# A change to a kernel

A Trainium2 kernel in Tile. Each change is traced through the code before it is run; then its result is given, and at the end why.

## The inputs

From the reference program:

~~~python
D_MODEL = 1024
BATCH = 1
SEQ = 512
DEPTH = 2
GRID_W = 64
CTX_LEN = 256
N_MIXERS = 2
NORM_EPS = 1e-6
DN_QK_HEADS = 8
DN_V_HEADS = 16
DN_HEAD_K = 128
DN_HEAD_V = 128
DN_KEY_DIM = DN_QK_HEADS * DN_HEAD_K
DN_VAL_DIM = DN_V_HEADS * DN_HEAD_V
DN_CONV_DIM = 2 * DN_KEY_DIM + DN_VAL_DIM
DN_CONV_K = 5
DN_CHUNK = 64
DN_IN_DIM = DN_CONV_DIM + DN_VAL_DIM + 4 * DN_V_HEADS
DT_MIN = 0.001
DT_MAX = 0.1
ATT_Q_HEADS = 8
ATT_KV_HEADS = 2
ATT_HEAD_DIM = 128
ATT_Q_DIM = ATT_Q_HEADS * ATT_HEAD_DIM
ATT_KV_DIM = ATT_KV_HEADS * ATT_HEAD_DIM
ATT_IN_DIM = ATT_Q_DIM + 2 * ATT_KV_DIM + ATT_Q_DIM
ATT_BLOCK = 128
ROPE_THETA = 10000.0
N_DN_LAYERS = (DEPTH + N_MIXERS - 1) // N_MIXERS
N_ATT_LAYERS = DEPTH // N_MIXERS
kernel_name = 'hybrid_deltanet_gqa_dit'
F32 = jnp.float32
_drawn_inputs = setup_inputs
def setup_inputs(seed: int = 0) -> dict:
    key = jax.random.key(seed)
    ks = jax.random.split(key, 20)
    nrm = lambda k, shape, scale: jax.random.normal(k, shape, F32) * scale
    d = D_MODEL
    n_dn, n_att = N_DN_LAYERS, N_ATT_LAYERS
    a_log = jnp.log(jax.random.uniform(ks[8], (n_dn, 2, DN_V_HEADS), F32, 1.0, 16.0))
    dt = jnp.exp(jax.random.uniform(ks[9], (n_dn, 2, DN_V_HEADS), F32, math.log(DT_MIN), math.log(DT_MAX)))
    dt_bias = dt + jnp.log(-jnp.expm1(-dt))
    return {
        'x': nrm(ks[0], (BATCH, SEQ, d), 1.0),
        'c': nrm(ks[1], (BATCH, d), 1.0),
        'ctx': nrm(ks[2], (BATCH, CTX_LEN, d), 1.0),
        'c_ctx': nrm(ks[3], (d,), 1.0),
        'norm_g': 1.0 + nrm(ks[4], (DEPTH, d), 0.02),
        'ada_w': nrm(ks[5], (DEPTH, d, 3 * d), 0.5 * d ** -0.5),
        'ada_b': nrm(ks[6], (DEPTH, 3 * d), 0.02),
        'dn_w_in': nrm(ks[7], (n_dn, d, DN_IN_DIM), d ** -0.5),
        'dn_conv_w': nrm(ks[10], (n_dn, DN_CONV_K, DN_CONV_DIM), DN_CONV_K ** -0.5),
        'dn_a_log': a_log,
        'dn_dt_bias': dt_bias,
        'dn_o_norm_g': 1.0 + nrm(ks[11], (n_dn, DN_HEAD_V), 0.02),
        'dn_w_out': nrm(ks[12], (n_dn, DN_VAL_DIM, d), DN_VAL_DIM ** -0.5),
        'att_w_in': nrm(ks[13], (n_att, d, ATT_IN_DIM), d ** -0.5),
        'att_q_norm_g': 1.0 + nrm(ks[14], (n_att, ATT_HEAD_DIM), 0.02),
        'att_k_norm_g': 1.0 + nrm(ks[15], (n_att, ATT_HEAD_DIM), 0.02),
        'att_w_out': nrm(ks[16], (n_att, ATT_Q_DIM, d), ATT_Q_DIM ** -0.5),
        'final_norm_g': 1.0 + nrm(ks[17], (d,), 0.02),
    }
def setup_inputs(seed=0):
    import zlib
    import numpy as np
    out = dict(_drawn_inputs(seed))
    spreads = {}
    factors = {'ctx': 2.784,
     'c_ctx': 2.693,
     'norm_g': 8.0,
     'ada_b': 3.435,
     'dn_o_norm_g': 8.0,
     'att_q_norm_g': 8.0,
     'att_k_norm_g': 8.0,
     'final_norm_g': 2.874}
    for name, (base, spread) in spreads.items():
        noise = np.random.default_rng([zlib.crc32(name.encode()), seed]).standard_normal(out[name].shape)
        drawn = base * np.exp(spread * noise) if base else spread * noise
        out[name] = __import__('jax').numpy.asarray(drawn.astype(out[name].dtype))
    for name, factor in factors.items():
        out[name] = (out[name] * factor).astype(out[name].dtype)
    return out
~~~

## The kernel

This version passes the check below. Parts that the changes do not touch are left out, as marked.

~~~python
from contextlib import ExitStack
import numpy as np
import concourse.bass as bass
import concourse.tile as tile
from concourse import mybir
F32 = mybir.dt.float32
F32R = mybir.dt.float32r
I32 = mybir.dt.int32
AF = mybir.ActivationFunctionType
ALU = mybir.AluOpType
AX = mybir.AxisListType
PSUM = bass.MemoryType.PSUM
DRAM = bass.MemoryType.DRAM
P = 128
D = 1024
KT = 8
NLAT, NCTX = 512, 256
NTOK = NLAT + NCTX
NT = 6
QH, VH = 8, 16
EPS = 1e-6
# ... lines 22 to 58 left out
def pair_info(t):
    if t < 2:
        return t, 4, 0
    return t - 2, 8, NCTX
# ... lines 63 to 69 left out
def bcast(ap, axis, n):
    a = ap.unsqueeze(axis)
    shape = list(a.shape)
    shape[axis] = n
    return a.to_broadcast(shape)
def backbone(tc, a, out):
    nc = tc.nc
    V, S, G, T = nc.vector, nc.scalar, nc.gpsimd, nc.tensor
    dma = nc.sync.dma_start
# ... lines 79 to 106 left out
    gate_d = [dtile([P, 2, D], "gate_d0"), dtile([P, 1, D], "gate_d1")]
    au = [ctile([P, 2, 2, KT], f"au{i}") for i in range(2)]
# ... lines 109 to 120 left out
    upool = tc.tile_pool(name="upool", bufs=1, side="left")
    up = upool.__enter__()
    uh = up.tile([P, KT, NTOK], F32R, tag="uh", name="uh")
    ul = up.tile([P, KT, NTOK], F32R, tag="ul", name="ul")
    rcount = [0]
    def rsqrt(x, mul=None, add=True, room=None, E=None):
# ... lines 127 to 148 stand in the diff
            E.scalar_tensor_tensor(t, y, -0.5, y, ALU.mult, ALU.mult)
            E.tensor_tensor(t, t, x, ALU.mult)
            E.scalar_tensor_tensor(x if i == 2 else y, t, 1.5, y, ALU.add, ALU.mult)
    psA = tc.tile_pool(name="psA", bufs=2, space=PSUM)
    pa = psA.__enter__()
    apool = tc.tile_pool(name="apool", bufs=2, side="left")
    ap_ = apool.__enter__()
    sc = ap_.tile([P, KT, 32], F32, tag="sc", name="sc", bufs=1)
    def ada_part(pool, i, blocks, rows, nm):
        for x, nb in enumerate(blocks):
            ps = pa.tile([P, 512], F32, tag="gq", name=f"pa{i}_{nb}")
            for kh in range(2):
                w = pool.tile([P, 4, 512], F32, tag="aw", name=f"aw{i}_{nb}{kh}", bufs=5 if i == 0 and nb < 4 else 2)
                dma(w, a["ada_w"][i].rearrange("(p k) n -> p k n", k=KT)[:, kh * 4:kh * 4 + 4, nb * 512:(nb + 1) * 512])
                for g in range(4):
                    T.matmul(ps[32 * g:32 * g + 32, :], sc[:, kh * 4 + g, :], w[:, g, :], start=kh == 0, stop=kh == 1, tile_position=(0, 32 * g))
            S.copy(rows[:, x, :], ps)
    def ada_cols(i, rows, half):
# ... lines 167 to 173 left out
        V.tensor_tensor(au[i][:, :, :, ks], pcv, bcast(bb, 1, 2), ALU.add)
        V.scalar_tensor_tensor(au[i][:, :, 1, ks], au[i][:, :, 1, ks], 1.0, bcast(chv[:, 48 + 8 * i + half * 4:52 + 8 * i + half * 4], 1, 2), ALU.add, ALU.mult)
    def ada_gate(pool, i, hf):
# ... lines 177 to 180 left out
        for j in range(2 - i):
            ps = pa.tile([P, 512], F32, tag="gq", name=f"pg{i}_{j}{hf}")
# ... lines 183 to 185 left out
            dma(gate_d[i][:, j, hf * 512:(hf + 1) * 512], gt)
    def ada_late(pool):
        yield ada_gate(pool, 0, 0)
        yield ada_gate(pool, 0, 1)
        for half in range(2):
            rows = pool.tile([P, 2, 512], F32, tag="rows", name=f"rows1{half}", bufs=1)
            yield ada_part(pool, 1, (half,), rows[:, 0:1], "l")
            ada_part(pool, 1, (2 + half,), rows[:, 1:2], "l")
            yield ada_cols(1, rows, half)
        yield ada_gate(pool, 1, 0)
        yield ada_gate(pool, 1, 1)
    with tc.tile_pool(name="st", bufs=1, side="right") as st:
        cc = st.tile([P, 2, KT], F32, tag="cc", name="cc")
        th0 = st.tile([P, 2, KT], F32, tag="th", name="th")
        vr = st.tile([64, P], F32, tag="vr", name="vr")
        cr = st.tile([P, 2, P], F32, tag="cr", name="cr")
        dma(cc[:, 0], a["c"][0].rearrange("(p k) -> p k", k=KT))
        dma(cc[:, 1], a["c_ctx"].rearrange("(p k) -> p k", k=KT))
# ... lines 204 to 206 left out
        for t in range(NT):
            x_t = st.tile([P, D], F32, tag=f"x{t}", name=f"x{t}")
            src = a["ctx"][0, t * P:(t + 1) * P, :] if t < 2 else a["x"][0, (t - 2) * P:(t - 1) * P, :]
            dma(x_t, src)
            xn.append(x_t)
# ... lines 212 to 215 left out
        S.activation(th0, cc, AF.Tanh, scale=0.5)
# ... lines 217 to 219 left out
        pv = pa.tile([P, 512], F32, tag="tr", name="pv")
        T.transpose(pv[:, 0:64], vr, ident[0:64, 0:64])
        V.tensor_copy(chv, pv[:, 0:64])
        pv2 = pa.tile([P, 512], F32, tag="tr", name="pv2")
# ... lines 224 to 228 left out
        junk = st.tile([P, D], F32, tag="junk", name="junk")
        for t in range(NT):
            S.activation(junk, xn[t], AF.Square, accum_out=ssq[:, t:t + 1])
        rsqrt(ssq, 1.0 / D)
# ... lines 233 to 241 left out
                    ps = pa.tile([P, 512], F32, tag="tr", name=f"px{k}_{j}")
# ... lines 243 to 252 left out
    def load_w(src, c0, m, nm, E=V):
# ... lines 254 to 260 left out
    tails, at, done = [], [0, None], []
# ... lines 262 to 279 left out
    def conv_silu(ct, nm, E=V, pool=None, bufs=2, pairs=False):
# ... lines 281 to 284 left out
        for ps, c0, n in ((p5, NCTX, NLAT), (p2, 0, NCTX)):
# ... lines 286 to 290 left out
        for ps, c0, n in ((p5, NCTX, NLAT), (p2, 0, NCTX)):
# ... lines 292 to 306 left out
        for hf in range(2):
# ... lines 308 to 310 left out
        pt = [pa.tile([P, 4, P], F32, tag="tr", name=f"tr{i}_{nm}") for i in range(2)]
# ... lines 312 to 328 left out
    ptab = pa.tile([P, NT, 64], F32, tag="tr", name="ptab")
# ... lines 330 to 359 left out
    pg = pa.tile([P, 512], F32, tag="tr", name="pg")
# ... lines 361 to 370 left out
    for dst, src in ((egV, eg), (elV, el), (gcV, gc)):
        for hf in range(2):
# ... lines 373 to 375 left out
    pl = pa.tile([P, 512], F32, tag="tr", name="pl")
    for hf in range(2):
# ... lines 378 to 382 left out
    pr = pa.tile([P, 512], F32, tag="tr", name="pr")
# ... lines 384 to 395 left out
        for hf in range(2):
# ... lines 397 to 402 left out
    def token_sums(s, nm, pool=None):
        if pool:
            sq = pool.tile([P, NTOK], F32, tag="sq", name=f"sq_{nm}", bufs=2)
        else:
            sq = ap_.tile([P, NT, P], F32, tag="tok", name=f"sq_{nm}").rearrange("p t k -> p (t k)")
        S.activation(sq, s, AF.Square)
        ps = pa.tile([P, 512], F32, tag="gq", name=f"ss_{nm}")
# ... lines 410 to 417 left out
        ps = token_sums(s, f"k{hh}", pool=late)
        r = ap_.tile([P, NT], F32, tag="kss", name=f"kss{hh}")
        V.tensor_scalar(r, ps[:, 0:NT], EPS, None, ALU.add)
        rsqrt(r, add=False)
# ... lines 422 to 428 left out
            pb = pa.tile([P, 4, P], F32, tag="tr", name=f"kb{i}_{hh}")
# ... lines 430 to 437 left out
        ps = token_sums(s, f"q{hh}", pool)
# ... lines 439 to 441 left out
        for w, src in enumerate((k_d, q_d)):
# ... lines 443 to 450 left out
    for _ in rest:
# ... lines 452 to 467 left out
    def decay_rows(t, v, nm, exchanged, tag="df", bufs=2):
        df = tp.tile([P, VH, 64], F32, tag=tag, name=f"df{v}" + nm, bufs=bufs)
        n = 32 if exchanged else 64
        for r0 in range(0, P, n):
            hf = r0 // 64
            src = gc_d[v ^ hf, hf, r0 // 32 % 2 if exchanged else 0, t * VH:(t + 1) * VH].rearrange("r c -> (r c)")
# ... lines 474 to 478 left out
        S.activation(df, df, AF.Exp, scale=-1.0)
# ... lines 480 to 557 left out
    def t_solve(t0, st_):
        L = st_[t0][0]
        E = G
# ... lines 561 to 564 left out
        for j in range(31):
            n = 31 - j
            tmp = tp.tile([P, 512], F32, tag="tmp", name=f"tmp{j}_{t0}")
# ... lines 568 to 576 left out
        nm = f"_{t}"
# ... lines 578 to 593 left out
        S.activation(pn, pp, AF.Copy, scale=-1.0)
# ... lines 595 to 624 left out
        for g_ in gens:
            yield from g_
    def pieces():
# ... lines 628 to 635 left out
        yield from join(2, 3)
        yield from join(4, 5)
    def v_head(h):
        s = conv_silu(16 + h, f"v{h}")
        def tail():
            pt = to_tokens(s, f"v{h}")
            vt = ap_.tile([P, NT, P], F32, tag="tok", name=f"vt{h}")
            for i, t0, n in halves():
                S.copy(vt[:, t0:t0 + n, :], pt[i][:, :n, :])
            nc.scalar.dma_start(v_d[h // 4].rearrange("t p h d -> p t h d")[:, :, h % 4, :], vt)
        tails.append((at[0], tail))
    def z_head(h):
        wh, wl = split.pop(32 + h)
        p2, p5 = gemm_T(wh, wl, P, f"z{h}")
        s = ap_.tile([P, NTOK], F32, tag="sil", name=f"zs{h}")
        for ps, c0, n in ((p2, 0, NCTX), (p5, NCTX, NLAT)):
            e0 = S.activation(s[:, c0:c0 + n], ps[:, :n], AF.Tanh, scale=0.5)
            e1 = V.scalar_tensor_tensor(s[:, c0:c0 + n], s[:, c0:c0 + n], 1.0, ps[:, :n], ALU.add, ALU.mult)
        done.append((e0.ins, e1.ins))
# ... lines 655 to 661 left out
    for n_, (f_, h) in enumerate(heads):
        for g_, h_ in heads[n_:n_ + 3]:
            c_ = column[g_] + h_
            if (g_, h_) not in ahead:
                ahead.add((g_, h_))
                split_ahead(c_, f"{c_}", G if g_ is q_head else V)
        at[0] = n_
        f_(h)
        with tc.issue_after(split_at[0]), tc.issue_after(split_at[1]), tc.issue_after(at[1]), tc.issue_after(done[-2][0]), tc.issue_after(done[-2][1]):
            for _ in range({q_head: 1, z_head: 3, v_head: 2}[f_]):
                next(work, None)
    turn_tails(0)
    for _ in work:
        pass
    with tc.issue_after(done[-2][1]):
        rsqrt(rq.rearrange("p t h -> p (t h)"))
# ... lines 678 to 694 left out
    def scale_pieces(t0, n):
        c = n * VH
        f, o_, y, w = (x[:, t0:t0 + n].rearrange("p t h -> p (t h)") for x in (fo, oss, oy, ow))
        r_ = rq[:, t0:t0 + n].rearrange("p t h -> p (t h)")
        by2 = lambda x: x.rearrange("p (h r) -> p h r", r=2)
        sp = (yield)[:, 0:c]
        V.tensor_copy(sp, o_)
        V.tensor_tensor(by2(sp), by2(sp), bcast(r_, 2, 2), ALU.mult)
        V.tensor_copy(w, sp)
        sp = (yield)[:, 0:c]
        V.tensor_copy(sp, w)
        V.tensor_tensor(by2(sp), by2(sp), bcast(r_, 2, 2), ALU.mult)
        V.tensor_scalar(f, sp, 1.0 / (128.0 * 128.0), EPS, ALU.mult, ALU.add)
        sp = (yield)[:, 0:c]
        V.tensor_single_scalar(sp.bitcast(I32), f.bitcast(I32), 1, ALU.logical_shift_right)
        V.tensor_scalar(y.bitcast(I32), sp.bitcast(I32), -1.0, float(0x5F3759DF), ALU.mult, ALU.add)
        for i in range(3):
            sp = (yield)[:, 0:c]
            V.tensor_scalar(sp, y, -0.5, None, ALU.mult)
            V.tensor_tensor(w, sp, y, ALU.mult)
            sp = (yield)[:, 0:c]
            V.tensor_copy(sp, w)
            V.tensor_tensor(sp, sp, f, ALU.mult)
            V.scalar_tensor_tensor(y, sp, 1.5, y, ALU.add, ALU.mult)
        sp = (yield)[:, 0:c]
        V.tensor_scalar(sp, y, 128.0 ** -0.5, None, ALU.mult)
        V.tensor_tensor(by2(f), by2(sp), bcast(r_, 2, 2), ALU.mult)
        for t in range(t0, t0 + n):
            for q in range(4):
                if q % 2 == 0:
# ... lines 725 to 736 stand in the diff
        if shared:
            V.tensor_tensor(wl[:, c:], w[:, c:], wh[:, c:], ALU.subtract)
        weights[n] = wh, wl
    fw_c = tc.tile_pool(name="fw", bufs=2, side="left", reuse_waits="tile")
    fw = fw_c.__enter__()
# ... lines 742 to 748 stand in the diff
        c = 0
        for c0, m in ZCOLS[gi]:
            dma(z[:, c:c + m], z_d[h, :, c0:c0 + m])
            c += m
        zs[n] = z
    def out_y(n, pt=None):
        gi, h = units0[n]
        z = zs.pop(n)
        if pt is None:
            pt = ptr.tile([P, 4, P], F32, tag="tr", name=f"pt{h}_{gi}")
        for j, (t, off, st_) in enumerate(GROUPS[gi]):
            T.transpose(pt[:, j, :], O[t][:, h, :], ident)
        for j, (t, off, st_) in enumerate(GROUPS[gi]):
            pj = pt[:, j].rearrange("p (a k) -> p a k", a=2)
            V.scalar_tensor_tensor(pj, pj, og, raw(z, off, [[st_, 2], [1, 64]]), ALU.mult, ALU.mult)
        y = [fw.tile([P, 3, P], F32R, tag=f"y{i}", name=f"y{i}_{h}_{gi}", bufs=3) for i in range(2)]
        S.copy(y[0], pt[:, :3])
        V.tensor_tensor(y[1], pt[:, :3], y[0], ALU.subtract)
        ys[n] = y
        return pt
    with tc.tile_pool(name="psC", bufs=2, space=PSUM, reuse_waits="tile") as pcx:
# ... lines 770 to 773 left out
        for hf in range(2):
# ... lines 775 to 781 left out
        def load_rows(dst, src, t):
            p, n, base = pair_info(t)
            for hf, c in ((0, p), (1, n - 1 - p)):
                c += base // 64
                d_ = dma(dst[hf * 64:hf * 64 + 64], src[c // 2, c % 2 * 64:c % 2 * 64 + 64])
            return d_.ins
        def load_step(s):
# ... lines 789 to 801 left out
            mark[1] = dma(Tt, t_d[t, :, visit]).ins
# ... lines 803 to 805 left out
            src = qk_d[t, :, visit]
            dma(QK[:, 0:8], src[:, 0:8])
            for hf in range(2):
                mark[1] = dma(QK[hf * 64:hf * 64 + 64, 8:16], src[64 - hf * 64:128 - hf * 64, 8:16]).ins
            if not same:
                p, n, base = pair_info(t)
                for hf, c in ((0, p), (1, n - 1 - p)):
                    c += base // 64
                    src = kt_d[c // 2, c % 2 * 64:c % 2 * 64 + 64]
                    for e_ in range(2):
                        r0 = (hf ^ e_) * 64
                        dma(kt[r0:r0 + 64, 4 * e_:4 * e_ + 4], src[:, 4 * e_:4 * e_ + 4])
# ... lines 818 to 821 left out
        def products(x):
# ... lines 823 to 829 left out
            for j in range(2):
# ... lines 831 to 839 left out
                for i in range(2):
                    S.activation(o[:, 2 * j + i], ks[:, 1, i], AF.Copy, scale=egV[:, visit, t, h0 + i:h0 + i + 1])
                if s < 11:
                    g_ = glb[:, visit, :, t, h0:h0 + 2]
                    G.tensor_tensor(St[hh], St[hh], bcast(g_, 3, P), ALU.mult)
            if visit == 1:
                oh = O[t][:, 4 * p:4 * p + 4]
                G.tensor_tensor(oh, oh, o, ALU.add)
            live[x] = [r]
        def solve(x):
# ... lines 850 to 860 left out
            mark[0] = S.copy(vn.rearrange("p (j i) d -> p j i d", j=2), pr_[:, :, 0:2]).ins
            vd = None
            if s < 11:
                vd = ch.tile([P, 4, P], F32, tag="vd", name=f"vd{x}", bufs=2)
                for c in range(4):
                    h = c // 2 * 8 + 2 * p + c % 2
                    S.activation(vd[:, c], vn[:, c], AF.Copy, scale=(elX if c > 1 else elV)[:, visit, t, h:h + 1]).ins
            live[x] = [vn, vd]
        def update(x):
# ... lines 870 to 872 left out
            vn, vd = live.pop(x)
            po = pcx.tile([P, 2, 4, P], F32, tag="pq", name=f"pq{x}", bufs=1)
            for i in range(2):
                for j in range(2):
                    for hf in range(2):
                        r0, i0 = hf * 64, (hf ^ j) * 64
                        T.matmul(po[r0:r0 + 64, j, i], QK[i0:i0 + 64, 8 * j + 2 * p + i, :], vn[i0:i0 + 64, 2 * j + i], start=True, stop=True)
# ... lines 880 to 889 left out
            V.tensor_tensor(ov, po[:, :, 0:2], ov, ALU.add)
            if s < 11:
                room_ = po[:, 0, 2:4].rearrange("p a b -> p (a b)")
            else:
                room_ = pcx.tile([P, 1024], F32, tag="su", name=f"room{x}", bufs=1)[:, 0:256]
            for _ in range(2 if x >= 42 else 1):
                if chores and x >= chores[0][0]:
                    try:
                        chores[0][1].send(room_)
                    except StopIteration:
                        chores.pop(0)
# ... lines 901 to 906 left out
        chores = [(24, scale_pieces(0, 2)), (39, scale_pieces(5, 1))]
        for _, g_ in chores:
            next(g_)
        with tc.manual_schedule(engines={T.engine, V.engine, S.engine}):
            for x in range(50):
# ... lines 912 to 917 left out
                        out_y(h, pcx.tile([P, 4, P], F32, tag="ks", name=f"pt{h}_0", bufs=2))
                if 0 <= x - 2 < 48:
                    update(x - 2)
                for x_, t, h in squares[:3 if x > 34 else 2]:
                    if x >= x_:
# ... lines 923 to 928 stand in the diff
            for _ in g_:
                pass
    ch_c.__exit__(None, None, None)
    tr_c = tc.tile_pool(name="psT", bufs=2, space=PSUM, reuse_waits="tile")
    ptr = tr_c.__enter__()
    PASS = ((0, 0), (0, 1), (1, 0))
    SCALE = 128.0 ** -0.5
    h_d = dtile([4, P, D], "h_d")
    tmp = es.enter_context(tc.tile_pool(name="tmp1", bufs=2, side="right", reuse_waits="tile"))
    hpool_c = tc.tile_pool(name="hpool", bufs=1, side="right", reuse_waits="tile")
    hpool = hpool_c.__enter__()
    h_t = [hpool.tile([P, D], F32, tag=f"h{t}", name=f"h{t}") for t in range(NT)]
# ... lines 941 to 943 left out
    wkv = [kp.tile([P, KT, 512], F32R, tag=f"wkv{i}", name=f"wkv{i}") for i in range(2)]
    uC = [kp.tile([P, KT, NCTX], F32R, tag=f"uC{i}", name=f"uC{i}") for i in range(2)]
    hsq = hpool.tile([P, NT, 2], F32, tag="hsq", name="hsq")
    gate0 = fw.tile([P, 2, D], F32, tag="gate0", name="gate0", bufs=1)
    def room(nm, n):
        ps = ptr.tile([P, 4, P], F32, tag="tr", name=f"room{nm}").rearrange("p a b -> p (a b)")
# ... lines 950 to 952 left out
    ORDER = [t for g_ in GROUPS for t, _, _ in g_]
    def products0(n, acc):
        gi, h = units0[n]
        y, ww = ys.pop(n), weights.pop(n)
        for j in range(3):
            for nh in range(2):
                for x, (i, k) in enumerate(PASS):
                    T.matmul(acc[j][nh], y[i][:, j, :], ww[k][:, nh * 512:(nh + 1) * 512], start=h == 0 and x == 0, stop=h == VH - 1 and x == 2)
    def gated(gi, acc):
        out_ = []
        for j, (t, _, _) in enumerate(GROUPS[gi]):
            for nh in range(2):
                gy = hpool.tile([P, 512], F32, tag="gy", name=f"gy{t}_{nh}", bufs=6)
                c = slice(nh * 512, (nh + 1) * 512)
                V.tensor_tensor(gy, acc[j][nh], gate0[:, 1 if t < 2 else 0, c], ALU.mult)
                out_.append((t, nh, gy))
        return out_
    def added(t, nh, gy, E):
        c = slice(nh * 512, (nh + 1) * 512)
        E.tensor_tensor(h_t[t][:, c], h_t[t][:, c], gy, ALU.add)
# ... lines 973 to 985 stand in the diff
        V.tensor_tensor(r, hsq[:, 3 * gi:3 * gi + 3, 0], hsq[:, 3 * gi:3 * gi + 3, 1], ALU.add)
        rsqrt(r, 1.0 / D, room=room_)
    def normed(t, E):
        r = hr[:, ORDER.index(t):ORDER.index(t) + 1]
        if E is S:
            S.activation(h_t[t], h_t[t], AF.Copy, scale=r)
        else:
            E.tensor_scalar(h_t[t], h_t[t], r, None, ALU.mult)
    def u_block(k, j, tiles, dst):
        n = len(tiles) * P
        ps = ptr.tile([P, 4, P], F32, tag="tr", name=f"ht{k}_{j}")
        for q, t in enumerate(tiles):
            T.transpose(ps[:, q, :], h_t[t][:, k * P:(k + 1) * P], ident)
        pv = ps.rearrange("p a b -> p (a b)")[:, 0:n]
        V.tensor_scalar(pv, pv, au[1][:, j, 1, k:k + 1], au[1][:, j, 0, k:k + 1], ALU.mult, ALU.add)
        S.copy(dst[0][:, k], pv)
        V.tensor_tensor(dst[1][:, k], pv, dst[0][:, k], ALU.subtract)
    manual = ExitStack()
# ... lines 1004 to 1023 stand in the diff
                    chores.pop(x)
                    break
        for t, h_ in squares[:5]:
            square_o(t, h_)
        squares = squares[5:]
        if n == 20:
            norms1(0, (pt[:, 3, 0:3], pt[:, 3, 64:67]))
        if n in (21, 22, 23):
            normed(ORDER[n - 21], S)
        if n >= 24:
            u_block(n - 24, 1, (0, 1), uC)
# ... lines 1035 to 1059 stand in the diff
    psF_c.__exit__(None, None, None)
    l1 = es.enter_context(tc.tile_pool(name="l1", bufs=1, side="left", reuse_waits="tile"))
    kT = [l1.tile([P, 2, NTOK], F32R, tag=f"kT{i}", name=f"kT{i}") for i in range(2)]
    vv = [l1.tile([P, NT, 256], F32R, tag=f"vv{i}", name=f"vv{i}") for i in range(2)]
    cg = [l1.tile([P, 4, P], F32, tag=f"cg{i}", name=f"cg{i}") for i in range(2)]
    sg = [l1.tile([P, 4, P], F32, tag=f"sg{i}", name=f"sg{i}") for i in range(2)]
    gemm_c = tc.tile_pool(name="l1g", bufs=1, side="left", reuse_waits="tile")
    gm = gemm_c.__enter__()
    uL = [gm.tile([P, KT, NLAT], F32R, tag=f"uL{i}", name=f"uL{i}") for i in range(2)]
    def split_w(dst, src, nm):
        n = src.shape[2]
        m = 1024 // n
        for k0 in range(0, KT, m):
            w = gm.tile([P, 1024], F32, tag="w1", name=f"w1{nm}_{k0}", bufs=2)
            wv = w.rearrange("p (k n) -> p k n", n=n)
            dma(wv, src[:, k0:k0 + m])
            G.tensor_copy(dst[0][:, k0:k0 + m], wv)
            G.tensor_tensor(dst[1][:, k0:k0 + m], wv, dst[0][:, k0:k0 + m], ALU.subtract)
    def load_q(p):
        wq = [gm.tile([P, KT, 256], F32R, tag=f"wq{i}", name=f"wq{p}_{i}") for i in range(2)]
        split_w(wq, wa[:, :, p * 256:(p + 1) * 256], f"q{p}")
        return wq
    def load_z(hq):
        wz = [gm.tile([P, KT, P], F32R, tag=f"wz{i}", name=f"wz{hq}_{i}", bufs=2) for i in range(2)]
        split_w(wz, wa[:, :, 1536 + hq * P:1536 + (hq + 1) * P], f"z{hq}")
        return wz
    qg = tmp.tile([P, 2, P], F32, tag="qg", name="qg", bufs=1)
# ... lines 1087 to 1096 left out
    def kv_block(k, tiles):
        for t in tiles:
            u_, c0 = (uC, t * P) if t < 2 else (uL, (t - 2) * P)
            for n_, (i, j) in enumerate(PASS):
                T.matmul(pkv[t], u_[i][:, k, c0:c0 + P], wkv[j][:, k], start=k == 0 and n_ == 0, stop=k == KT - 1 and n_ == 2)
    ksq = tmp.tile([P, NT, 2], F32, tag="ksq", name="ksq", bufs=1)
    def kv_norm(tiles, nm):
        for t in tiles:
            for h in range(2):
                jk = tmp.tile([P, P], F32, tag="jk", name=f"kj{t}{h}")
# ... lines 1107 to 1131 stand in the diff
        for h in range(2):
            T.transpose(ps[:, h, :], x[:, h], ident)
        hi, lo = (y[:, h0:h0 + 2, c0:c0 + P] for y in dst)
        S.copy(hi, ps[:, :2])
        V.tensor_tensor(lo, ps[:, :2], hi, ALU.subtract)
    krs = {}
# ... lines 1138 to 1148 stand in the diff
    def rope_by(w_, s_):
        m_ = SCALE if w_ == 0 else 1.0
        c = slice(s_ * 64, s_ * 64 + 64)
        gs, go = (bcast(qg[:, w_, x * 64:x * 64 + 64], 1, 4) for x in (s_, 1 - s_))
        V.scalar_tensor_tensor(cg[w_][:, :, c], rope[:, :, 0], m_, gs, ALU.mult, ALU.mult)
        V.scalar_tensor_tensor(sg[w_][:, :, c], rope[:, :, 1], m_ if s_ else -m_, go, ALU.mult, ALU.mult)
    for k in range(KT):
        kv_block(k, (0, 1))
# ... lines 1157 to 1176 stand in the diff
    yT = [yp.tile([P, 8, NLAT], F32R, tag=f"yT{i}", name=f"yT{i}", bufs=1) for i in range(2)]
    at_c = tc.tile_pool(name="at", bufs=2, side="right", reuse_waits="tile")
    at = at_c.__enter__()
    pg = [pP.tile([P, 512], F32, tag=f"kv{i}", name=f"pg{i}") for i in range(2)]
    qTs, zts, pTs, prs = {}, {}, {}, {}
    def q_main(p, t):
        if t == 0:
            qTs["w", p] = load_q(p)
            qTs[p] = [at.tile([P, 2, NLAT], F32R, tag=f"qT{i}", name=f"qT{p}_{i}") for i in range(2)]
            qTs["s", p] = at.tile([P, 4, 2], F32, tag="sq", name=f"sq{p}")
        wq = qTs["w", p]
        pgq = pg[1 - t % 2].rearrange("p (t n) -> p t n", t=2)[:, t // 2]
        for q in range(4):
            for k in range(2 * q, 2 * q + 2):
                for n_, (i, j) in enumerate(PASS):
                    T.matmul(pgq, uL[i][:, k, t * P:(t + 1) * P], wq[j][:, k], start=k == 0 and n_ == 0, stop=k == KT - 1 and n_ == 2)
            yield
# ... lines 1194 to 1205 stand in the diff
        if half == 0:
            zts["w", hq] = zw if hq == 0 else load_z(hq)
        wz = zts["w", hq]
        b = 0 if hq == 0 else 1 - hq % 2
        for k in range(half * 4, half * 4 + 4):
            for n_, (i, j) in enumerate(PASS):
                T.matmul(pg[b], wz[j][:, k], uL[i][:, k], start=k == 0 and n_ == 0, stop=k == KT - 1 and n_ == 2)
            yield
    def z_post(hq, half):
        if half == 1:
            pz = pg[0 if hq == 0 else 1 - hq % 2]
            zt = at.tile([P, NLAT], F32, tag="zt", name=f"zt{hq}", bufs=3)
            S.activation(zt, pz, AF.Tanh, scale=0.5)
            V.scalar_tensor_tensor(zt, zt, 1.0, pz, ALU.add, ALU.mult)
            zts[hq] = zt
    def scores(u):
        hq, t = divmod(u, 4)
        g, b = hq // 4, u % 2
        own, shared = (slice(0, 512), slice(512, 768)) if b == 0 else (slice(256, 768), slice(0, 256))
        for c in (own, shared):
# ... lines 1226 to 1236 stand in the diff
        V.reciprocal(sm, sm)
        prs[u] = pr, sm
    def scaled(u):
        pr, sm = prs[u]
        S.activation(pr, pr, AF.Copy, scale=sm)
    def turn(u, i3):
        t = u % 4
        if t % 2 == 0 and i3 == 0:
            pTs[u // 2] = [at.tile([P, NT, 256], F32R, tag=f"pT{i}", name=f"pT{u // 2}_{i}") for i in range(2)]
        pT = pTs[u // 2]
        pr, _ = prs[u]
        ps = ptr.tile([P, 4, P], F32, tag="tr", name=f"pt{u}_{i3}")
        for j in range(3):
            T.transpose(ps[:, j, :], pr[:, (i3 * 3 + j) * P:(i3 * 3 + j + 1) * P], ident)
# ... lines 1251 to 1256 stand in the diff
        pT = pTs.pop(u2)
        for kt_ in range(NT):
            for n_, (i, j) in enumerate(PASS):
                T.matmul(po[:, 0:256], vv[i][:, kt_, g * P:(g + 1) * P], pT[j][:, kt_], start=kt_ == 0 and n_ == 0, stop=kt_ == NT - 1 and n_ == 2)
        y32 = at.tile([P, 256], F32, tag="y32", name=f"ay{u2}", bufs=1)
        V.scalar_tensor_tensor(y32, po[:, 0:256], 0.5, zts[hq][:, c0:c0 + 256], ALU.mult, ALU.mult)
        ys = [y[:, hq, c0:c0 + 256] for y in yT]
        S.copy(ys[0], y32)
        G.tensor_tensor(ys[1], y32, ys[0], ALU.subtract)
    pieces1 = {}
    for p in range(4):
        u0 = 8 * p
        pieces1[u0], pieces1[u0 + 1] = (z_main, z_post, 2 * p + 1, 0), (z_main, z_post, 2 * p + 1, 1)
        if p < 3:
            for t in range(4):
                pieces1[u0 + 2 + t] = (q_main, q_post, p + 1, t)
            pieces1[u0 + 6], pieces1[u0 + 7] = (z_main, z_post, 2 * p + 2, 0), (z_main, z_post, 2 * p + 2, 1)
    def out_parts(k, t, acc):
        for nh in range(2):
            for n_, (i, j) in enumerate(PASS):
                T.matmul(acc[nh], yT[i][:, k, t * P:(t + 1) * P], wo[j][:, k, nh * 512:(nh + 1) * 512], start=k == 0 and n_ == 0, stop=k == KT - 1 and n_ == 2)
            yield
    def out_block(k, t, acc):
        for _ in out_parts(k, t, acc):
            pass
    def whole(g_):
# ... lines 1283 to 1320 stand in the diff
        if u in pieces1:
            f_, post, x, y = pieces1[u]
            main = f_(x, y)
            posts[u + 1] = lambda post=post, x=x, y=y: post(x, y)
            if post is q_post:
                turns[u + 2] = (x, y)
        if 27 <= u < 32:
            main = out_parts(u - 27, 0, pg)
        next(main, None)
        next(main, None)
        if 0 <= u - 2 < 32:
            turn(u - 2, 0)
        next(main, None)
        if 0 <= u - 2 < 32:
            turn(u - 2, 1)
            prs.pop(u - 2)
        if u < 32:
            scaled(u)
        whole(main)
        if u == 25:
            posts.pop(26)()
            gemm_c.__exit__(None, None, None)
            wo_c = tc.tile_pool(name="wo", bufs=2, side="left", reuse_waits="tile")
# ... lines 1344 to 1350 stand in the diff
        if u >= 4 and u % 2 == 0:
            values((u - 4) // 2)
    manual.close()
    psA_c.__exit__(None, None, None)
    at_c.__exit__(None, None, None)
    with tc.tile_pool(name="fo", bufs=2, side="right", reuse_waits="tile") as f2, tc.tile_pool(name="psO", bufs=1, space=PSUM, reuse_waits="tile") as pO:
        fg = f2.tile([P, D], F32, tag="fg", name="fg", bufs=1)
        dma(fg, a["final_norm_g"].unsqueeze(0).partition_broadcast(P).squeeze(1))
        gate1 = f2.tile([P, 1, D], F32, tag="gate1", name="gate1", bufs=1)
        dma(gate1, gate_d[1])
        acc = [pg]
        for t in (1, 2):
            acc.append([pO.tile([P, 512], F32, tag=f"ps{t}{nh}", name=f"pso{t}{nh}") for nh in range(2)])
        acc.append([ptr.tile([P, 512], F32, tag="tr", name=f"pso3{nh}") for nh in range(2)])
        ss = f2.tile([P, 4, 2], F32, tag="ss", name="ss", bufs=1)
        for t in range(4):
            hs = f2.tile([P, D], F32, tag="hs", name=f"hs{t}")
            dma(hs, h_d[t])
            jk = f2.tile([P, D], F32, tag="jko", name=f"jko{t}")
            if t < 3:
                for k in range(5 if t == 0 else 0, KT):
                    out_block(k, t, acc[t])
            for nh in range(2):
                c = slice(nh * 512, nh * 512 + 512)
                if t == 3:
                    for k in range(KT):
                        for n_, (i, j) in enumerate(PASS):
                            T.matmul(acc[t][nh], yT[i][:, k, t * P:(t + 1) * P], wo[j][:, k, c], start=k == 0 and n_ == 0, stop=k == KT - 1 and n_ == 2)
                V.tensor_tensor(jk[:, c], acc[t][nh], gate1[:, 0, c], ALU.mult)
                V.tensor_tensor(hs[:, c], hs[:, c], jk[:, c], ALU.add)
                S.activation(jk[:, c], hs[:, c], AF.Square, accum_out=ss[:, t, nh:nh + 1])
            r = ss[:, t, 0:1]
            V.tensor_tensor(r, r, ss[:, t, 1:2], ALU.add)
            rsqrt(r, 1.0 / D)
# ... lines 1385 to 1392 left out
_INS = ["x", "c", "ctx", "c_ctx", "norm_g", "ada_w", "ada_b", "dn_w_in", "dn_conv_w", "dn_a_log", "dn_dt_bias",
        "dn_o_norm_g", "dn_w_out", "att_w_in", "att_q_norm_g", "att_k_norm_g", "att_w_out", "final_norm_g"]
def kernel(**inputs):
# ... lines 1396 to 1412 left out
    out = nc.dram_tensor("out_0", (1, NLAT, D), F32, kind="ExternalOutput").ap()
# ... lines 1414 to 1417 left out
~~~

## The check

Each version is built for the chip and then run in the instruction-level simulator with its race detector on. The run must end, and the outputs must be finite and agree with the reference within bounds. A version can fail by a data race, a semaphore race, a deadlock, NaN or inf, wrong values, a read of memory that it has not written, or a refusal by the build. The simulator fills memory that was never written with NaN and refuses most reads of bytes that still belong to an earlier tile. Tile gives a tile its slot at its first write; tiles of one tag take their slots in the order in which the code first writes them, while other ready work may be reordered; a deadlock over slots is found when the kernel is built. The race detector takes semaphore waits and drains, with what follows from them, as order. Queue order serves between TensorE's matmuls and transposes, except in the row-tile case below; on another engine it does not order a compute instruction's write after an earlier compute instruction's read, whatever the distance. It also counts as data races, when nothing orders them, two engines on one PSUM bank and 32-partition quadrant, reads included; two matmuls from different row tiles of one tiling mode into one bank and quadrant; and two Pool instructions in which different Q7 cores both read or both write the same 16 partitions, the cores being counted from each operand's start partition. A wait on an engine's compute instruction covers its earlier compute instructions. Most reads of SBUF or PSUM bytes last written under another tensor's name are refused, padding included.

## Change 1, to the kernel above

~~~diff
--- before.py
+++ after.py
@@ -127,22 +127,25 @@
         shape = list(x.shape)
         rcount[0] += 1
         y, t = (rsp.tile([P, NT * VH], F32, tag=f"rs{i}", name=f"rs{i}_{rcount[0]}")[:, 0:shape[1]] for i in range(2))
-        if not add:
+        if not add or room:
             pass
         elif mul is None:
             V.tensor_scalar(x, x, EPS, None, ALU.add)
         else:
             V.tensor_scalar(x, x, mul, EPS, ALU.mult, ALU.add)
-        V.tensor_single_scalar(y.bitcast(I32), x.bitcast(I32), 1, ALU.logical_shift_right)
         if room:
             yp, t = room
-            V.tensor_scalar(yp.bitcast(I32), y.bitcast(I32), -1.0, float(0x5F3759DF), ALU.mult, ALU.add)
+            V.tensor_scalar(yp, x, mul, EPS, ALU.mult, ALU.add)
+            V.tensor_copy(x, yp)
+            V.tensor_single_scalar(t.bitcast(I32), yp.bitcast(I32), 1, ALU.logical_shift_right)
+            V.tensor_scalar(yp.bitcast(I32), t.bitcast(I32), -1.0, float(0x5F3759DF), ALU.mult, ALU.add)
             for i in range(3):
                 V.tensor_copy(y, yp)
                 V.scalar_tensor_tensor(t, yp, -0.5, y, ALU.mult, ALU.mult)
                 V.tensor_tensor(t, t, x, ALU.mult)
                 V.scalar_tensor_tensor(x if i == 2 else yp, t, 1.5, y, ALU.add, ALU.mult)
             return
+        V.tensor_single_scalar(y.bitcast(I32), x.bitcast(I32), 1, ALU.logical_shift_right)
         V.tensor_scalar(y.bitcast(I32), y.bitcast(I32), -1.0, float(0x5F3759DF), ALU.mult, ALU.add)
         E = E or V
         for i in range(3):
@@ -725,12 +728,16 @@
                     yield
                 h = slice(4 * q, 4 * q + 4)
                 G.tensor_tensor(O[t][:, h], O[t][:, h], bcast(fo[:, t, h], 2, P), ALU.mult)
+    def out_load(n):
+        gi, h = units0[n]
+        w = fw.tile([P, D], F32, tag="w", name=f"wo{h}_{gi}", bufs=3)
+        w_at[n] = dma(w, a["dn_w_out"][0, h * P:(h + 1) * P, :]).ins
+        loaded[n] = w
     def out_weights(n, shared=True):
         gi, h = units0[n]
-        w = fw.tile([P, D], F32, tag="w", name=f"wo{h}_{gi}")
+        w = loaded.pop(n)
         wh = fw.tile([P, D], F32R, tag="wh", name=f"woh{h}_{gi}")
         wl = fw.tile([P, D], F32R, tag="wl", name=f"wol{h}_{gi}")
-        w_at[n] = dma(w, a["dn_w_out"][0, h * P:(h + 1) * P, :]).ins
         S.copy(wh, w)
         c = 512 if shared else D
         G.tensor_tensor(wl[:, :c], w[:, :c], wh[:, :c], ALU.subtract)
@@ -742,7 +749,7 @@
     GROUPS = (((0, 0, 192), (1, 64, 64), (5, 256, 64)), ((4, 128, 64), (3, 64, 192), (2, 0, 320)))
     ZCOLS = (((0, 256), (NCTX + 192, 128)), ((NCTX, 192), (NCTX + 320, 192)))
     units0 = [(gi, h) for gi in range(2) for h in range(VH)]
-    ys, weights, zs, w_at = {}, {}, {}, {}
+    ys, weights, zs, w_at, loaded = {}, {}, {}, {}, {}
     def out_z(n):
         gi, h = units0[n]
         z = fw.tile([P, 3 * P], F32, tag="z", name=f"z{h}_{gi}", bufs=3)
@@ -923,6 +930,7 @@
                         square_o(t, h)
                         squares = squares[1:]
                 if x in (45, 46):
+                    out_load(x - 45)
                     out_weights(x - 45, False)
                     out_z(x - 45)
         for _, g_ in chores:
@@ -973,13 +981,12 @@
         S.activation(gy, h_t[t][:, c], AF.Square, accum_out=hsq[:, ORDER.index(t), nh:nh + 1])
         if t >= 2 and nh == 1:
             dma(h_d[t - 2], h_t[t])
-    def load_h(gi):
-        for t, _, _ in GROUPS[gi]:
-            p, n, _ = pair_info(t)
-            src = a["ctx"][0] if t < 2 else a["x"][0]
-            for hf in range(2):
-                c = p if hf == 0 else n - 1 - p
-                dma(h_t[t][hf * 64:hf * 64 + 64, :], src[c * 64:c * 64 + 64, :])
+    def load_h(t):
+        p, n, _ = pair_info(t)
+        src = a["ctx"][0] if t < 2 else a["x"][0]
+        for hf in range(2):
+            c = p if hf == 0 else n - 1 - p
+            dma(h_t[t][hf * 64:hf * 64 + 64, :], src[c * 64:c * 64 + 64, :])
     hr = hpool.tile([P, NT], F32, tag="hr", name="hr")
     def norms1(gi, room_):
         r = hr[:, 3 * gi:3 * gi + 3]
@@ -1004,20 +1011,26 @@
     manual.enter_context(tc.manual_schedule(engines={T.engine, V.engine, S.engine}))
     with tc.issue_after(mark[1]):
         out_z(2)
-    chores = {4: scale_pieces(4, 1), 7: scale_pieces(3, 1), 10: scale_pieces(2, 1)}
+        out_load(2)
+    chores = {3: scale_pieces(4, 1), 6: scale_pieces(3, 1), 9: scale_pieces(2, 1)}
     for g_ in chores.values():
         next(g_)
     squares = [(t, h) for t in (4, 3, 2) for h in range(VH)]
     late_adds = []
+    loads0 = {3: lambda: load_h(0), 5: lambda: load_h(1), 7: lambda: load_h(5), 9: lambda: dma(gate0[:, 0], gate_d[0][:, 0]), 11: lambda: dma(gate0[:, 1], gate_d[0][:, 1]), 13: lambda: load_h(4), 18: lambda: load_h(3), 20: lambda: load_h(2)}
     for n in range(len(units0)):
         gi, h = units0[n]
         if h == 0:
             acc = [[pf.tile([P, 512], F32, tag=f"po{j}{nh}", name=f"po{gi}{j}{nh}") for nh in range(2)] for j in range(3)]
         if n + 3 < len(units0):
             out_z(n + 3)
+            out_load(n + 3)
+        if n in loads0:
+            with tc.issue_after(w_at[n + 3]):
+                loads0[n]()
         pt = out_y(n + 2) if n + 2 < len(units0) else None
         for x in [x for x in chores if x <= n]:
-            for _ in range(3):
+            for _ in range(4):
                 try:
                     chores[x].send(pt[:, 3])
                 except StopIteration:
@@ -1035,25 +1048,21 @@
         products0(n, acc)
         if h == VH - 1:
             late_adds = gated(gi, acc)
-        if n in (4, 10):
-            with tc.issue_after(w_at[n + 1]):
-                load_h(n // 10)
-                if n == 4:
-                    dma(gate0, gate_d[0])
         if n + 2 < len(units0):
             out_weights(n + 2)
         if n in (16, 17, 18):
             for x in range(2):
                 added(*late_adds.pop(0), G)
+        if gi == 1 and h in (4, 6, 8, 10):
+            S.copy(wkv[0][:, k0:k0 + 2], wv)
+            G.tensor_tensor(wkv[1][:, k0:k0 + 2], wv, wkv[0][:, k0:k0 + 2], ALU.subtract)
         if gi == 1 and h in (3, 5, 7, 9):
             k0 = h - 3
-            w = fw.tile([P, D], F32, tag="w", name=f"w1kv_{k0}")
+            w = fw.tile([P, D], F32, tag="w", name=f"w1kv_{k0}", bufs=3)
             wv = w.rearrange("p (k n) -> p k n", n=512)
             dma(wv, wa[:, k0:k0 + 2, 1024:1536])
-            S.copy(wkv[0][:, k0:k0 + 2], wv)
-            G.tensor_tensor(wkv[1][:, k0:k0 + 2], wv, wkv[0][:, k0:k0 + 2], ALU.subtract)
     for t, nh, gy in late_adds:
-        added(t, nh, gy, G if nh == 0 else V)
+        added(t, nh, gy, V)
     opool_x = [fw_c, opool_c, gates_c]
     for p_ in opool_x:
         p_.__exit__(None, None, None)
@@ -1107,25 +1116,25 @@
                 S.activation(jk, pkv[t][:, h * P:(h + 1) * P], AF.Square, accum_out=ksq[:, t, h:h + 1])
         kr_ = ksq[:, tiles[0]:tiles[-1] + 1].rearrange("p t h -> p (t h)")
         rsqrt(kr_, 1.0 / P, room=room(f"k{nm}", 2 * len(tiles)))
+    def kv_values(tiles):
         for t in tiles:
             S.copy(vv[0][:, t], pkv[t][:, 256:512])
             V.tensor_tensor(vv[1][:, t], pkv[t][:, 256:512], vv[0][:, t], ALU.subtract)
     def swapped(ap):
         return raw(ap, 64, [[-64, 2], [1, 64]])
-    def rotated(x, r, which, t, nm):
-        o = tmp.tile([P, 2, P], F32, tag="qr", name=f"qr{nm}", bufs=2)
-        tm = tmp.tile([P, 2, P], F32, tag="tm", name=f"tm{nm}", bufs=2)
+    def rotated(x, r, which, t, nm, room_):
+        o = tmp.tile([P, 2, P], F32, tag="qr", name=f"qr{nm}", bufs=3)
+        tm = tmp.tile([P, 2, P], F32, tag="tm", name=f"tm{nm}", bufs=1)
         if r is None:
-            V.tensor_tensor(o, x, bcast(cg[which][:, t], 1, 2), ALU.mult)
             for s_ in range(2):
                 c, c_ = slice(s_ * 64, s_ * 64 + 64), slice(64 - s_ * 64, 128 - s_ * 64)
                 V.tensor_tensor(tm[:, :, c], x[:, :, c_], bcast(sg[which][:, t, c], 1, 2), ALU.mult)
-            G.tensor_tensor(o, o, tm, ALU.add)
-            return o
-        for h in range(2):
-            V.scalar_tensor_tensor(o[:, h], x[:, h], r[:, h:h + 1], cg[which][:, t], ALU.mult, ALU.mult)
-            V.scalar_tensor_tensor(tm[:, h].rearrange("p (s d) -> p s d", s=2), swapped(x[:, h]), r[:, h:h + 1], sg[which][:, t].rearrange("p (s d) -> p s d", s=2), ALU.mult, ALU.mult)
-        G.tensor_tensor(o, o, tm, ALU.add)
+            V.tensor_tensor(room_, x, bcast(cg[which][:, t], 1, 2), ALU.mult)
+        else:
+            for h in range(2):
+                V.scalar_tensor_tensor(tm[:, h].rearrange("p (s d) -> p s d", s=2), swapped(x[:, h]), r[:, h:h + 1], sg[which][:, t].rearrange("p (s d) -> p s d", s=2), ALU.mult, ALU.mult)
+                V.scalar_tensor_tensor(room_[:, h], x[:, h], r[:, h:h + 1], cg[which][:, t], ALU.mult, ALU.mult)
+        V.tensor_tensor(o, room_, tm, ALU.add)
         return o
     def to_T(x, dst, h0, c0, nm):
         ps = ptr.tile([P, 4, P], F32, tag="tr", name=f"qt{nm}")
@@ -1138,11 +1147,11 @@
     def k_turned(t):
         x = pkv[t][:, 0:256].rearrange("p (h d) -> p h d", h=2)
         if t < 2:
-            kr = tmp.tile([P, 2, P], F32, tag="qr", name=f"kr{t}", bufs=2)
+            kr = tmp.tile([P, 2, P], F32, tag="qr", name=f"kr{t}", bufs=3)
             for h in range(2):
                 V.scalar_tensor_tensor(kr[:, h], x[:, h], ksq[:, t, h:h + 1], qg[:, 1], ALU.mult, ALU.mult)
         else:
-            kr = rotated(x, ksq[:, t], 1, t - 2, f"k{t}")
+            kr = rotated(x, ksq[:, t], 1, t - 2, f"k{t}", x)
         krs[t] = kr
     def k_to_T(t):
         to_T(krs.pop(t), kT, 0, t * P, f"k{t}")
@@ -1157,20 +1166,29 @@
     norms1(1, room("hl", 3))
     for t, E in ((4, S), (3, V), (2, S)):
         normed(t, E)
-    u_block(0, 0, (2, 3, 4, 5), uL)
-    for k in range(KT):
-        if k + 1 < KT:
-            u_block(k + 1, 0, (2, 3, 4, 5), uL)
-        kv_block(k, (2, 3, 4, 5))
-        if k == 2:
+    LAT = (2, 3, 4, 5)
+    u_block(0, 0, LAT, uL)
+    for k in range(4):
+        for k_ in (2 * k + 1, 2 * k + 2):
+            if k_ < KT:
+                u_block(k_, 0, LAT, uL)
+        kv_block(k, LAT)
+        if k == 1:
             kv_norm((0, 1), "c")
-        if k in (3, 4):
-            k_turned(k - 3)
-            rope_by(1, k - 3)
-        if k in (4, 5):
-            k_to_T(k - 4)
-        if k in (5, 6):
-            rope_by(0, k - 5)
+            kv_values((0, 1))
+        if k in (2, 3):
+            k_turned(k - 2)
+            rope_by(1, k - 2)
+    for t in LAT:
+        for k in range(4, KT):
+            kv_block(k, (t,))
+        if t < 4:
+            k_to_T(t - 2)
+            rope_by(0, t - 2)
+        if t == 3:
+            kv_norm((2, 3), "a")
+        if t > 3:
+            k_turned(t - 2)
     kv_c.__exit__(None, None, None)
     hpool_c.__exit__(None, None, None)
     yp = es.enter_context(tc.tile_pool(name="yp", bufs=1, side="right", reuse_waits="tile"))
@@ -1194,12 +1212,27 @@
     def q_post(p, t):
         pgq = pg[1 - t % 2].rearrange("p (t n) -> p t n", t=2)[:, t // 2]
         sq = qTs["s", p]
-        qTs["r", p, t] = rotated(pgq.rearrange("p (h d) -> p h d", h=2), None, 0, t, f"q{p}{t}")
+        free = pg[1 - t % 2].rearrange("p (t n) -> p t n", t=2)[:, 1 - t // 2]
+        x, room_ = (y.rearrange("p (h d) -> p h d", h=2) for y in (pgq, pgq if p == 0 else free))
         for h in range(2):
             jk = tmp.tile([P, P], F32, tag="jk", name=f"qj{p}{t}{h}")
             S.activation(jk, pgq[:, h * P:(h + 1) * P], AF.Square, accum_out=sq[:, t, h:h + 1])
-        if t == 3:
-            rsqrt(sq.rearrange("p t h -> p (t h)"), 1.0 / P)
+        qTs["r", p, t] = rotated(x, None, 0, t, f"q{p}{t}", room_)
+    def q_norm(p):
+        x = qTs["s", p].rearrange("p t h -> p (t h)")
+        y = at.tile([P, 8], F32, tag="qy", name=f"qy{p}", bufs=1)
+        sp = (yield)[:, 0:8]
+        V.tensor_scalar(sp, x, 1.0 / P, EPS, ALU.mult, ALU.add)
+        V.tensor_copy(x, sp)
+        V.tensor_single_scalar(sp.bitcast(I32), sp.bitcast(I32), 1, ALU.logical_shift_right)
+        V.tensor_scalar(sp.bitcast(I32), sp.bitcast(I32), -1.0, float(0x5F3759DF), ALU.mult, ALU.add)
+        V.tensor_copy(y, sp)
+        for i in range(3):
+            sp = (yield)[:, 0:8]
+            V.tensor_scalar(sp, y, -0.5, None, ALU.mult)
+            V.tensor_tensor(sp, sp, y, ALU.mult)
+            V.tensor_tensor(sp, sp, x, ALU.mult)
+            V.scalar_tensor_tensor(x if i == 2 else y, sp, 1.5, y, ALU.add, ALU.mult)
     def q_to_T(p, t):
         to_T(qTs.pop(("r", p, t)), qTs[p], 0, t * P, f"q{p}{t}")
     def z_main(hq, half):
@@ -1226,11 +1259,11 @@
             for n_, (i, j) in enumerate(PASS):
                 q = qTs[hq // 2][i][:, hq % 2, t * P:(t + 1) * P]
                 T.matmul(s3[:, b, c], q, kT[j][:, g, c], start=n_ == 0, stop=n_ == 2)
-        nm_ = po[:, 256 + 4 * b:257 + 4 * b]
+        nm_ = at.tile([P, 1], F32, tag="nx", name=f"nx{u}", bufs=3)
         V.tensor_reduce(nm_, s3[:, b], AX.X, ALU.max, negate=True)
         nms = at.tile([P, 1], F32, tag="nm", name=f"nm{u}", bufs=3)
         r = qTs["s", hq // 2][:, t, hq % 2:hq % 2 + 1]
-        V.tensor_tensor(nms, nm_, r, ALU.mult)
+        S.activation(nms, nm_, AF.Copy, scale=r)
         pr = at.tile([P, NTOK], F32, tag="pr", name=f"pr{u}", bufs=3)
         sm = at.tile([P, 1], F32, tag="sm", name=f"sm{u}", bufs=3)
         S.activation(pr, s3[:, b], AF.Exp, bias=nms, scale=r, accum_out=sm)
@@ -1251,6 +1284,12 @@
         hi, lo = (x[:, i3 * 3:i3 * 3 + 3, (t % 2) * P:(t % 2 + 1) * P] for x in pT)
         S.copy(hi, ps[:, :3])
         V.tensor_tensor(lo, ps[:, :3], hi, ALU.subtract)
+        if chain:
+            try:
+                chain[0].send(ps[:, 3])
+            except StopIteration:
+                chain.pop()
+    chain = []
     def values(u2):
         hq, c0 = u2 // 2, (u2 % 2) * 256
         g = hq // 4
@@ -1283,38 +1322,49 @@
         for _ in g_:
             pass
     whole(z_main(0, 0))
-    kv_norm((2, 3, 4, 5), "l")
+    kv_values((2, 3))
+    kv_norm((4, 5), "b")
     whole(z_main(0, 1))
-    k_turned(2)
+    k_to_T(2)
+    k_turned(4)
     z_post(0, 1)
     whole(q_main(0, 0))
-    k_to_T(2)
-    k_turned(3)
+    k_to_T(3)
+    k_turned(5)
+    whole(q_main(0, 2))
+    k_to_T(4)
+    q_post(0, 0)
     whole(q_main(0, 1))
-    k_to_T(3)
-    q_post(0, 0)
-    k_turned(4)
-    whole(q_main(0, 2))
-    q_to_T(0, 0)
-    k_to_T(4)
-    q_post(0, 1)
-    k_turned(5)
-    whole(q_main(0, 3))
-    q_to_T(0, 1)
     k_to_T(5)
     q_post(0, 2)
+    kv_values((4, 5))
+    whole(q_main(0, 3))
+    q_to_T(0, 0)
+    q_post(0, 1)
+    q_to_T(0, 2)
     q_post(0, 3)
+    g_ = q_norm(0)
+    next(g_)
+    sp = ptr.tile([P, 4, P], F32, tag="tr", name="roomq0")[:, 3]
+    for _ in range(4):
+        try:
+            g_.send(sp)
+        except StopIteration:
+            pass
     psG_c.__exit__(None, None, None)
     psA_c = tc.tile_pool(name="psS", bufs=1, space=PSUM, reuse_waits="tile")
     pS = psA_c.__enter__()
     s3 = pS.tile([P, 2, NTOK], F32, tag="s3", name="s3")
     po = pS.tile([P, 512], F32, tag="po", name="po1")
-    posts, turns = {}, {0: (0, 2), 1: (0, 3)}
+    posts, turns = {}, {0: (0, 1), 1: (0, 3)}
     for u in range(32 + 4):
         if u in turns:
             q_to_T(*turns[u])
         if u in posts:
             posts[u]()
+        if u % 8 == 6 and u < 24:
+            chain.append(q_norm(u // 8 + 1))
+            next(chain[0])
         if u < 32:
             scores(u)
         main = iter(())
@@ -1344,7 +1394,7 @@
             wp = wo_c.__enter__()
             wo = [wp.tile([P, KT, D], F32R, tag=f"wo{i}", name=f"wo{i}", bufs=1) for i in range(2)]
             for k in range(KT):
-                w = wp.tile([P, D], F32, tag="w", name=f"wf{k}")
+                w = wp.tile([P, D], F32, tag="w", name=f"wf{k}", bufs=3)
                 dma(w, a["att_w_out"][0, k * P:(k + 1) * P, :])
                 G.tensor_copy(wo[0][:, k], w)
                 G.tensor_tensor(wo[1][:, k], w, wo[0][:, k], ALU.subtract)
~~~

### Trace

1. Hunks in order.
 - `rsqrt`: the room branch forms `mul*x+EPS` in PSUM (`yp`), copies it to `x`, and shifts into the room's `t`.
 - `out_load`/`out_weights`: the `w` load is split off, tag `w` goes to 3 slots, and `loaded` is new.
 - x = 45, 46: `out_load` comes before `out_weights`.
 - `load_h(t)`: now per tile.
 - Unit loop: `out_load(2)`, chores start at 3, 6, 9 (before 4, 7, 10), 4 sends per trip (before 3), and `loads0` replaces the bulk loads.
 - kv weights: split one unit after their load; last adds all on V.
 - `kv_values`, `rotated(..., room_)`, `qr` 3 slots, `tm` 1 slot.
 - Latent kv loop reordered.
 - `q_post`/`q_norm`; `scores` puts `nm_` in SBUF and scales on S.
 - `turn` feeds `chain`; prologue reordered; `wf` 3 slots.

2. `rsqrt` with room. `V.tensor_scalar(yp, x, mul, EPS, ...)` writes PSUM from SBUF in fp32. `t` is written from `yp` before the magic line reads `t`. In the loop, `scalar_tensor_tensor(t, yp, -0.5, y)` has one PSUM tensor input and `t*x` has one, as the Trainium skill requires of VectorE. At i = 2 `x` is output, after its last read. All three printed callers with a room pass a `mul` (1/D, 1/D, 1/P). Closed.

3. `loaded`. Trip 0: `out_load(3)`, then `out_weights(2)` pops 2, loaded before the loop. Middle trip 15: load 18, pop 17. Last: load 31 at n = 28, pop 31 at n = 29. Every pop has its key. `w_at[n + 3]` for n = 3..20 is set by the `out_load(n + 3)` just above. Closed.

4. Tag `w` with 3 slots around the kv loads. First writes run w21 (n=18), w22 (n=19), kv0 (n=19), w23 (n=20), w24 (n=21), kv2 (n=21), w25 (n=22). By threes: w23 needs w21, used at n=19; w24 needs w22, used at n=20; kv2 needs kv0, split at n=20; w25 needs w23, used at n=21 before kv2's load. No wait points forward. At h = 4 the split uses `k0` = 0 and `wv` from h = 3; at h = 10 it uses `k0` = 6. Closed.

5. `loads0`. Group 0 tiles 0, 1, 5 load at n = 3, 5, 7 and `added` reads them from n = 16. Both `gate0` halves load at 9 and 11, `gated` reads at n = 15. Tiles 4, 3, 2 load at 13, 18, 20 and are added after the loop. Closed.

6. Chores: does a generator get enough sends? `scale_pieces` with n = 1 yields 1 + 1 + 1 + 6 + 1, then twice in the q loop (`if q % 2 == 0:` followed by `yield`), twelve in all. After `next`, the twelfth send raises StopIteration. Four sends over three trips make twelve, so chores occupy n = 3–5, 6–8, 9–11. They finish before `out_y(16)` at n = 14. The count closes.

7. Chores: are their inputs complete at the new start? The first send runs `V.tensor_copy(sp, o_)`, where `o_` is `oss[:, t0:t0 + n]` flattened, c = 16 columns. The per-head sums come from `squares = [(t, h) for t in (4, 3, 2) for h in range(VH)]`, consumed by `for t, h_ in squares[:5]: square_o(t, h_)`, which stands after the chores loop in the trip.
 - n = 0: (4,0)..(4,4). n = 1: (4,5)..(4,9). n = 2: (4,10)..(4,14). Fifteen heads so far.
 - n = 3: the chores loop comes first, key 3 <= 3, and the first send copies all 16 columns of tile 4. (4,15), item 15, is squared only afterwards in the same trip.
 - n = 6: the chore for tile 3 reads, with items 0–29 done; (3,14) and (3,15), items 30 and 31, follow it.
 - n = 9: the chore for tile 2 reads with items 0–44 done; items 45–47, (2,13)..(2,15), follow.
 With starts 4, 7, 10, items 0–19, 0–34 and 0–49 were done: every head was covered. The new starts are one trip early.

8. Can scheduling hide step 7? `manual.enter_context(tc.manual_schedule(engines={T.engine, V.engine, S.engine}))` covers the loop. Dependencies follow traced order: the copy is traced before the square, so the later write waits for the read as a WAR. No order lets the copy see that column. The list is rebuilt with all 16 heads of 4, 3 and 2, so the earlier phase's list is not the source of them.

9. What stands in that column? The body of `square_o` and the creation of `oss` are left out; the printed use, sixteen columns per tile and one call per (t, h), fits one column per call. Without an initial fill, the column holds either nothing written or bytes under an earlier tensor's name, which the simulator refuses. A fill in the left-out lines would turn it into wrong values: the sum of head 15 would be missing. No fill is printed.

10. `rotated` in place. `tm` reads swapped `x` before `room_` overwrites it, and `o` reads PSUM `room_` and SBUF `tm`: one PSUM input. For k, `kv_norm` reads `x` before `k_turned`. For p = 0 the squares precede `rotated`. For p > 0 the free half is the other t's: at t = 0 not yet written by that p's t = 2, at t = 2 already consumed. Closed.

11. `qr` with 3 slots: live sets are {kr0, kr1}, {kr2, kr3}, {kr4, kr5}, {kr5, q00}, {q00, q02}, {q02, q01}, {q01, q03}. Turns (0,1) and (0,3) match. Closed.

12. `q_norm`: four yields, four sends in the prologue; in the loop two sends at u = 6 and two at u = 7, before `scores(8)` uses p = 1. `q_post(1,3)` is posted for u = 6, ahead of the append. `ps[:, 3]` is outside the three transposes. `nms` from S with `scale=r` is a legal pointer scale. Closed.

13. Weighing. Slots, keys and room changes close. The chores' early start is certain on every schedule: at n = 3 V reads tile 4's head 15 sum before any printed line writes it. The forecast is a refused read of unwritten or foreign bytes, with wrong values the alternative should the bytes be prefilled.

Verdict before the run: it reads memory that it has not written, or goes out of bounds (chance of passing: 6 in 100).

### Result

The version read memory that it had not written, or went out of bounds.

~~~text
RuntimeError: Attempt to read data for sbuf tensor oss_7092 (id: 617) accessed memory that's potentially conflicting with
  - sc_113 (line 159, 
~~~

## Trying a fix

Step 7 found this fault. The read of oss_7092 is the copy from o_ that opens each chore: at n = 3, 6 and 9 it runs before the last heads are squared. Step 9 foresaw foreign bytes there; the message, cut after line 159, names sc_113. Starts 4, 7 and 10 restore complete sums and keep four sends.

~~~diff
--- before.py
+++ after.py
@@ -1013,5 +1013,5 @@
         out_z(2)
         out_load(2)
-    chores = {3: scale_pieces(4, 1), 6: scale_pieces(3, 1), 9: scale_pieces(2, 1)}
+    chores = {4: scale_pieces(4, 1), 7: scale_pieces(3, 1), 10: scale_pieces(2, 1)}
     for g_ in chores.values():
         next(g_)
~~~

At n = 4, 7 and 10 the squares done number 20, 35 and 50, against 16, 32 and 48 needed. Four sends in each of three trips end the chores at n = 6, 9 and 12, before out_y(16) at n = 14. The patch adds no tile. What remains is a second fault in the untested later parts: the in-place rotated, q_norm in the turns' spare quarter, or the moved loads. Their counts close on reading, so a pass is likelier. Chance of passing: 83 in 100.

The patched version passed the check.

The check passes, so the keys 4, 7 and 10 cure the fault: all sixteen sums precede each read. The start one trip earlier is given up; four sends per trip stay. The patched version was not run on a chip. The forecast's "number 20, 35 and 50" is wrong at the end: the list holds 48 squares, all done by n = 10. The other hunks passed together and were not tested alone.

## Why change 1 failed

The deciding rule is the check's stated refusal of bytes last written under another tensor's name. Before the change, the later keys of `chores` protected the copy: `square_o` stands after the sends within a trip, but enough earlier trips had passed to give every head its sum. A chip would be harmed too: by the code's order the copy precedes the sum, so head 15's scale would come from stale bytes and reach `fo` and `O`.

The trace in hindsight. The forecast was right. Step 7 decided it by its count, and step 8 settled that the later square only waits for the read. Three details are off: step 2 speaks of three callers with a room where two `rsqrt` calls with one are printed, step 7's items 0–49 are slots, since the list ends at item 47, and step 11's list leaves out {kr3, kr4}, which also fits in three slots.

Step 9 rested on left-out lines: the body of `square_o` and the creation of `oss`. The message settles its doubt: no fill covered the bytes read. The failing run reached the simulator, so the build had already tested the keys and slots of steps 3, 4 and 11; it does not test the reads, values and order of the other steps past the fault, though the patched version, which differs from the failing one only in the keys of `chores`, passed with all those lines in place. The runs showed no second fault.

To carry over. When a consumer in a unit loop is moved to an earlier trip, count how many producer items the earlier trips have issued, and note whether the producer stands before or after the consumer within the trip.
